# Decoder layer with dilated attention, gated recurrence, memory attention and product-key experts

A Trainium2 kernel in raw Bass, and a series of changes to it. Each change is traced through the code, then its result is given.

The kernel takes the sequence in two halves of 512 tokens: four heads with a gated recurrence, three dilated attention groups and memory attention, then gated mixing, a normalisation and a product-key top-k, and it ends with an expert phase over eight blocks of 128 tokens. The sync engine streams 128-column weight tiles into two `w_raw` buffers, gpsimd splits each into `w_hi` and `w_lo`, and the tensor engine multiplies them into PSUM in three passes. The scalar and vector engines empty PSUM, and the expert phase gathers table rows into rings and accumulates them through diagonal matrices. Within a phase the order comes from counted semaphores, many of them seeded by an initial increment so that first trips pass, and from `Steps`, which numbers an engine's marks per trip. Between phases the tensor, scalar and vector engines meet in `cross`, which drains each of them and waits on `stage`.

## The inputs

The reference program's inputs, by name, type and shape:

~~~text
x: float32 [1, 1024, 1024]
mem: float32 [1, 256, 1024]
w_in: float32 [1, 1024, 10240]
b_gate: float32 [1, 3072]
w_mem_kv: float32 [1, 1024, 1024]
rel_bias: float32 [32, 12]
hgrn_lb: float32 [2, 512]
hgrn_norm_w: float32 [1, 512]
w_branch: float32 [1, 3, 512, 1024]
w_out: float32 [1, 1024, 1024]
ln1_g: float32 [1, 1024]
ln1_b: float32 [1, 1024]
w_peer_q: float32 [1, 1024, 2048]
peer_sub_keys: float32 [1, 8, 2, 128, 128]
peer_u: float32 [1, 16384, 1024]
peer_v: float32 [1, 16384, 1024]
ln2_g: float32 [1, 1024]
ln2_b: float32 [1, 1024]
~~~

## The kernel

This version passes the check below. Parts that the changes do not touch are left out, as marked.

~~~python
import math
from contextlib import ExitStack
import numpy as np
import concourse.bass as bass
from concourse import mybir
F32 = mybir.dt.float32
F32R = mybir.dt.float32r
U32 = mybir.dt.uint32
ALU = mybir.AluOpType
ACT = mybir.ActivationFunctionType
AX = mybir.AxisListType.X
P = 128
S = 1024
D = 1024
KD = D // P
HALF = 512
NHALF = S // HALF
NB = HALF // P
NH = 4
G = 3
DIL = (1, 4, 16)
MEM = 256
CH = 64
NCH = HALF // CH
N_EXP = 16384
PH = 8
TOPK = 16
SLOTS = PH * TOPK
ALPHA = 2.0 ** 0.25
EPS = 1e-5
SCALE = 128.0 ** -0.5
NEG = -1e30
LOW = -3e38
BUCKETS = 32
BUCKET_MAX_DIST = 2048
BATCH = 4
RING = 4
NBATCH = SLOTS // BATCH
C_Q, C_K, C_V = 0, G * NH * P, 2 * G * NH * P
C_HG = 3 * G * NH * P
C_MQ = C_HG + 4 * NH * P
C_GATE = C_MQ + NH * P
HEAD_TILES = [("f", C_HG), ("i", C_HG + 512), ("hq", C_HG + 1024), ("g", C_HG + 1536), ("mq", C_MQ)]
for _g in range(G):
    HEAD_TILES += [(f"k{_g}", C_K + 512 * _g), (f"v{_g}", C_V + 512 * _g), (f"q{_g}", C_Q + 512 * _g)]
NT_HEAD = len(HEAD_TILES)
NT_MID = 6
T_MID = NH * NT_HEAD
T_OUT = T_MID + KD * NT_MID
T_PQ = T_OUT + KD
NT = T_PQ + 2 * PH
# ... lines 52 to 64 left out
def shape_constants():
# ... lines 66 to 69 left out
    return {
# ... lines 71 to 73 left out
        "c_causal": np.tile(causal, (1, NB)),
        "c_resets": np.tile(resets, (P, 1)),
        "c_mean": np.full((P, P), 1.0 / P, np.float32),
        "c_iota": np.tile(np.arange(TOPK, dtype=np.float32), (P, PH * TOPK)),
    }
class Steps:
    def __init__(self, sem, names, seed=1):
        self.sem = sem
        self.seed = seed
        self.names = names
        self.n = len(names)
        self.at = {name: i + 1 for i, name in enumerate(names)}
        assert len(self.at) == self.n, "two steps of one name"
        self.emitted = 0
    def after(self, name, it):
        return (it + self.seed) * self.n + self.at[name]
    def mark(self, name):
        assert self.names[self.emitted % self.n] == name, (self.names[self.emitted % self.n], name)
        self.emitted += 1
        return self.sem, 1
class Banks:
    def __init__(self, jobs, banks):
        self.bank = {j: banks[i % len(banks)] for i, j in enumerate(jobs)}
        self.before = {}
        for i, j in enumerate(jobs):
            mine = [k for k in jobs if self.bank[k] == self.bank[j]]
            n = mine.index(j)
            self.before[j] = (mine[n - 1], 0) if n else (mine[-1], 1)
PE_HEAD = """P:f P:i P:hq P:g P:mq Ti P:k0 sc P:v0 Tkl P:q0 Tv0 u0 u1 P:k1 qk0a qk0b qma qmb P:v1 ho
P:q1 Tv1 pmp pmc pvm P:k2 p0p p0c lb0 ms P:v2 pv0 qk1a qk1b P:q2 Tv2 p1p p1c lb1 pv1 qk2a qk2b
p2p p2c lb2 pv2""".split()
JOBS = [n for n in PE_HEAD if ":" not in n]
DVE_HEAD = """fa key gm scan d1 inat qe ke d2 kl scm qa vt0 s0 s1 s2 s3 s4 s5 s6 s7 s8
# ... lines 107 to 109 left out
ACT_HEAD = """f i hq sg mq ln e1 e1n k0 e2 e3 kln q0 vn0 k1 x0_0 x0_1 x0_2 x0_3 ln0 xm_0 xm_1 xm_2 xm_3
sq q1 vn1 vmh cmp ovm k2 c0p lbc0 rs ov0 x1_0 x1_1 x1_2 x1_3 ln1 q2 vn2 c1p lbc1 ov1
x2_0 x2_1 x2_2 x2_3 ln2 c2p lbc2 ov2 me""".split()
TILE_EVAC = {"f": ("A", "f"), "i": ("A", "i"), "hq": ("A", "hq"), "g": ("V", "gm"), "mq": ("A", "mq")}
for _g in range(G):
    TILE_EVAC |= {f"k{_g}": ("A", f"k{_g}"), f"v{_g}": ("V", f"vt{_g}"), f"q{_g}": ("A", f"q{_g}")}
JOB_EVAC = {
# ... lines 117 to 125 left out
def layer(nc, A):
# ... lines 127 to 134 left out
    def dram(name, shape, dt=F32):
        return nc.dram_tensor(name, shape, dt, kind="Internal").ap()
# ... lines 137 to 146 left out
    with ctx:
        def sem(name):
            return ctx.enter_context(nc.semaphore(name))
        base = (nc.sbuf_base + 31) // 32 * 32
        top = [base, base]
        def at(name, shape, dt=F32, offset=None):
            size = (int(np.prod(shape[1:])) * 4 + 31) // 32 * 32
            if offset is None:
                offset = top[0]
            top[0] = offset + size
            top[1] = max(top[1], top[0])
            return nc.alloc_sbuf_tensor_at(name, list(shape), dt, offset=offset)
# ... lines 159 to 266 left out
        ps = [ctx.enter_context(nc.psum_tensor(f"ps{i}", [P, HALF], F32)) for i in range(8)]
        PJ = [0, 1]
# ... lines 269 to 273 left out
        w_landed = [sem(f"w_landed{i}") for i in range(2)]
        w_split = [sem(f"w_split{i}") for i in range(2)]
        w_used = [sem(f"w_used{i}") for i in range(2)]
        xn_in = sem("xn_in")
        stage = sem("stage")
        waited = sem("waited")
        PE = Steps(sem("pe_head"), PE_HEAD)
        V = Steps(sem("dve_head"), DVE_HEAD)
        AC = Steps(sem("act_head"), ACT_HEAD)
        BY = {"A": AC, "V": V}
        edge_in = [sem(f"edge_in{g}") for g in range(G)]
        spilled = [sem(f"spilled{g}") for g in range(G)]
        MP = Steps(sem("mid_pe"), "G0 B0 G1 B1 G2 B2".split())
        MA = Steps(sem("mid_act"), "s0 s1 s2".split())
        MV = Steps(sem("mid_dve"), "g0 g1 a1 g2 a2 hi lo".split())
        OP = Steps(sem("out_pe"), "O0 O1 T0 T1".split())
        OA = Steps(sem("out_act"), "c0 c1".split())
        OV = Steps(sem("out_dve"), "r0 r1".split())
        res_in = sem("res_in")
        LV = Steps(sem("ln_dve"), [f"{n}{tb}" for tb in range(NB) for n in ("st", "ag", "ep", "rc", "nm", "sg", "sb")])
        LA = Steps(sem("ln_act"), [f"sq{tb}" for tb in range(NB)])
        h1_out = sem("h1_out")
        XP = Steps(sem("xt_pe"), [f"t{k}" for k in range(KD)])
        XA = Steps(sem("xt_act"), [f"hi{k}" for k in range(KD)])
        XV = Steps(sem("xt_dve"), [f"lo{k}" for k in range(KD)])
        QP = Steps(sem("pq_pe"), "Q0 Q1".split())
        QA = Steps(sem("pq_act"), "c0 c1".split())
        TP = Steps(sem("topk_pe"), [f"s{q}" for q in range(4)])
        TA = Steps(sem("topk_act"), "qs ex".split())
        TK = Steps(sem("topk_dve"), [f"{n}{q}" for q in range(4) for n in ("max", "at", "rest", "max2", "at2")]
                   + "indf cand cmax cat crest cmax2 cat2 pos1 pos2 posf eq0 in0 got0 eq1 in1 got1 idx gsub gsum grec gate".split())
        o_split = sem("o_split")
        tk_in, tk_out = sem("tk_in"), sem("tk_out")
        p_dots, p_gelu, p_coef, p_diag, p_acc = (sem(n) for n in ("p_dots", "p_gelu", "p_coef", "p_diag", "p_acc"))
        p_idx = sem("p_idx")
# ... lines 309 to 314 left out
        FA = Steps(sem("fin_act"), "c0 c1 sq".split(), seed=2)
        FV = Steps(sem("fin_dve"), "st ag ep rc nm sg sb".split())
        p_out = [sem(f"p_out{i}") for i in range(2)]
        block = ctx.enter_context(nc.Block())
        def psum_by_residue(t, dil):
            return t.rearrange("p (j r) -> p r j", r=dil)
        def grouped(t, dil):
            return t.rearrange("p (r j) -> p r j", r=dil)
        def apart(eng):
            eng.sem_inc(waited, 1)
        def cross(eng, n):
            eng.drain().then_inc(stage, 1)
            eng.wait_ge(stage, 3 * n)
        def edge_value(g, hf, h):
            per = 32 if g == 0 else 16
            return per * (h + 1) if hf == 0 else per * NH + (per + 32) * (h + 1)
        def boundary(hf, k):
            return 2 + 6 * hf + k
        @block.sync
        def _(sp):
# ... lines 335 to 359 left out
                        sp.dma_start(tab[:, g * NH + h, :], src).then_inc(setup_dma, 16)
                        n += 1
                for h in range(NH):
                    for u in range(4):
                        src = bass.AP(tensor=bias_skew.tensor, offset=(2 * NH + h) * P * 384 + 31, ap=[[383, 32], [32, 2], [1, 32]])
                        dst = tab[32 * u:32 * u + 32, 2 * NH + h, :].rearrange("p (t k) -> p t k", t=2)[:, :, 32 * u:32 * u + 32]
                        sp.dma_start(dst, src).then_inc(setup_dma, 16)
                        n += 1
            sp.wait_ge(setup_dma, 16 * n)
            sp.dma_start(bias_tabs[1].rearrange("a p k -> p a k"), tab[:, :, :]).then_inc(setup_dma, 16)
            sp.wait_ge(setup_dma, 16 * n + 16)
            sp.sem_inc(xn_in, 1)
            sp.wait_ge(setup_dve, 9)
            sp.dma_start(bias_tabs[0].rearrange("a p k -> p a k"), tab[:, :, :]).then_inc(setup_dma, 16)
            sp.wait_ge(setup_act, 24)
            sp.dma_start(subkeys_t, sk_t[:, :, :]).then_inc(setup_dma, 16)
            sp.wait_ge(setup_dma, 16 * n + 48)
            def weight(n, src, k=KD):
                b, half_n = n
                sp.wait_ge(w_split[b], 2 * half_n + 2)
                apart(sp)
                sp.dma_start(w_raw[b][:, 0:k, :], src).then_inc(w_landed[b], 16)
            for hf in range(NHALF):
                t0 = hf * NT // 2
                sp.wait_ge(stage, 3 * (boundary(hf, 0) - 1))
                sp.dma_start(x_n[:, :, :], x_d[0, hf * HALF:(hf + 1) * HALF, :].rearrange("(b p) d -> p b d", p=P)).then_inc(xn_in, 16)
                with sp.Fori(0, NH) as h:
                    it = NH * hf + h
                    for t, (name, c0) in enumerate(HEAD_TILES):
                        if name[0] == "k":
                            g = int(name[1])
                            sp.wait_ge(PE.sem, PE.after(f"pv{g}", it - 1))
                            apart(sp)
                            sp.wait_ge(V.sem, V.after(("l0b", "l1b", "l2b")[g], it - 1))
                            apart(sp)
                            if g == 0:
                                sp.dma_start(bias[:, 0, :], bias_tabs[1, bass.ds(h, 1)].rearrange("a p k -> (a p) k")).then_inc(edge_in[g], 16)
                            sp.dma_start(bias[:, g + 1, :], bias_tabs[hf, bass.ds(g * NH + h, 1)].rearrange("a p k -> (a p) k")).then_inc(edge_in[g], 16)
                            if hf == 1:
# ... lines 399 to 412 left out
                sp.dma_start(ln_g[:, :], A["ln1_g"].to_broadcast([P, D])).then_inc(res_in, 16)
                sp.dma_start(ln_b[:, :], A["ln1_b"].to_broadcast([P, D])).then_inc(res_in, 16)
                with sp.Fori(0, KD // 2) as e:
                    for t in range(2):
                        weight((t, t0 + T_OUT // 2 + e), w_out[:, :, bass.ds(2 * P * e + P * t, P)])
                with sp.Fori(0, PH) as e:
                    for t in range(2):
                        weight((t, t0 + T_PQ // 2 + e), w_pq[:, :, bass.ds(2 * P * e + P * t, P)])
                sp.wait_ge(stage, 3 * boundary(hf, 3))
                sp.dma_start(h1_d[NB * hf:NB * hf + NB].rearrange("b p d -> p b d"), res[:, :, :]).then_inc(h1_out, 16)
                sp.dma_start(skt[:, :, :], subkeys_t).then_inc(tk_in, 16)
                sp.wait_ge(stage, 3 * boundary(hf, 4))
                sp.dma_start(iota[:, :, :].rearrange("p a b -> p (a b)"), A["c_iota"]).then_inc(tk_in, 16)
                with sp.Fori(0, NB) as tb:
                    sp.wait_ge(TK.sem, TK.after("gate", NB * hf + tb))
                    apart(sp)
                    sp.dma_start(idx_d[bass.ds(NB * hf + tb, 1)].rearrange("a p k -> (a p) k"), idxu[:, :]).then_inc(tk_out, 16)
                    sp.dma_start(gate_d[bass.ds(NB * hf + tb, 1)].rearrange("a p k -> (a p) k"), gout[:, :]).then_inc(tk_out, 16)
                sp.wait_ge(h1_out, 16 * (hf + 1))
                sp.wait_ge(tk_out, 32 * NB * (hf + 1) + 32)
            sp.wait_ge(stage, 3 * boundary(1, 5))
            sp.dma_start(g2[:, :], A["ln2_g"].to_broadcast([P, D])).then_inc(par_in, 16)
            sp.dma_start(b2[:, :], A["ln2_b"].to_broadcast([P, D])).then_inc(par_in, 16)
            def load_block(tb, o):
                sp.dma_start(h1[o][:, :], h1_d[bass.ds(tb, 1)].rearrange("a p d -> (a p) d")).then_inc(blk_in[o], 16)
                sp.dma_start(pidx[o][:, :], idx_d[bass.ds(tb, 1)].rearrange("a p d -> (a p) d")).then_inc(blk_in[o], 16)
                sp.dma_start(pgate[o][:, :], gate_d[bass.ds(tb, 1)].rearrange("a p d -> (a p) d")).then_inc(blk_in[o], 16)
            def store_block(tb, o):
                sp.wait_ge(FV.sem, FV.after("sb", tb))
                apart(sp)
                sp.dma_start(out_d[0, bass.ds(P * tb, P), :], res2[o][:, :]).then_inc(p_out[o], 16)
            NBLK = NHALF * NB
            for o in range(2):
                load_block(o, o)
            with sp.Fori(0, NBLK // 2 - 1) as i:
                for o in range(2):
                    store_block(2 * i + o, o)
                    load_block(2 * i + o + 2, o)
            for o in range(2):
                store_block(NBLK - 2 + o, o)
            for o in range(2):
                sp.wait_ge(p_out[o], 16 * (NBLK // 2) + 16)
        @block.gpsimd
        def _(pool):
            for b in range(2):
                pool.sem_inc(w_split[b], 2)
            pool.memset(zero1[:, :], 0.0).then_inc(p_const, 1)
            pool.wait_ge(p_const, 1)
            with pool.Fori(0, NHALF * NT // 2) as m:
                for b in range(2):
                    pool.wait_ge(w_landed[b], 16 * m + 16)
                    pool.wait_ge(w_used[b], m + 1)
                    pool.tensor_tensor(out=w_hi[b][:, :, :], in0=w_raw[b][:, :, :],
                                       in1=zero1[:, :].unsqueeze(2).to_broadcast([P, KD, P]), op=ALU.add).then_inc(w_split[b], 1)
                    pool.wait_ge(w_split[b], 2 * m + 3)
                    pool.tensor_tensor(out=w_lo[b][:, :, :], in0=w_raw[b][:, :, :], in1=w_hi[b][:, :, :].bitcast(F32),
                                       op=ALU.subtract).then_inc(w_split[b], 1)
            with pool.Fori(0, NHALF * NB // 2) as i:
                for o in range(2):
                    tb = 2 * i + o
                    pool.wait_ge(blk_in[o], 48 * i + 48)
                    apart(pool)
                    with pool.Fori(0, NBATCH // RING) as q:
                        for r in range(RING):
                            b = NBATCH * tb + RING * q + r
                            pool.wait_ge(p_acc, b + 1)
                            pool.tensor_copy(icol[:, r, :], pidx[o][:, bass.ds(BATCH * (RING * q + r), BATCH)]).then_inc(p_idx, 1)
                            pool.wait_ge(p_idx, b + 1)
                            pool.wait_ge(p_dots, b + 1)
                            apart(pool)
                            for s in range(BATCH):
                                pool.indirect_dma_start(
                                    out=u_ring[:, BATCH * r + s, :], out_offset=None, in_=u_tab,
                                    in_offset=bass.IndirectOffsetOnAxis(ap=icol[:, r, s:s + 1], axis=0)).then_inc(u_in[BATCH * r + s], 16)
                            for s in range(BATCH):
                                pool.indirect_dma_start(
                                    out=v_ring[:, BATCH * r + s, :], out_offset=None, in_=v_tab,
                                    in_offset=bass.IndirectOffsetOnAxis(ap=icol[:, r, s:s + 1], axis=0)).then_inc(v_in[BATCH * r + s], 16)
        @block.tensor
        def _(pe):
            pe.sem_inc(PE.sem, PE.n)
            for st in (MP, OP, XP, QP, TP):
                pe.sem_inc(st.sem, st.n)
            pe.sem_inc(p_acc, RING)
            pe.sem_inc(w_used[0], 1)
            pe.wait_ge(const_in, 160)
            pe.transpose(ps[0][:, 0:36], rows36[:, :], ident[0:36, 0:36]).then_inc(setup_pe, 1)
            for g in range(G):
                pe.matmul(ps[1 + g][0:NH, 0:384], relb[:, NH * g:NH * g + NH], onehot[:, g, :],
                          start=True, stop=True).then_inc(setup_pe, 1)
            pe.wait_ge(setup_in, 64)
            for q in range(4):
                if q >= 2:
                    pe.wait_ge(setup_act, 20 + q - 1)
                for j in range(4):
                    last = pe.transpose(ps[4 + q % 2][:, P * j:P * j + P], sk_n[:, 4 * q + j, :], ident[:, :])
                last.then_inc(setup_pe, 1)
            for q in range(4):
                if q >= 2:
                    pe.wait_ge(setup_act, 24 + q - 1)
                for j in range(4):
                    k, m = 2 * q + j // 2, j % 2
                    last = pe.transpose(ps[6 + q % 2][:, P * j:P * j + P], mem_n[:, m, P * k:P * k + P], ident[:, :])
                last.then_inc(setup_pe, 1)
            pe.wait_ge(setup_act, 28)
            pe.wait_ge(setup_dve, 10)
            for h in range(NH):
                for k in range(KD):
                    last = pe.matmul(ps[h // 2][:, MEM * (h % 2):MEM * (h % 2) + MEM], wkv[:, k, P * h:P * h + P], mem_t[:, k, :],
                                     start=(k == 0), stop=(k == KD - 1))
            last.then_inc(setup_pe, 1)
            for m in range(2):
                for k in range(KD):
                    last = pe.matmul(ps[2 + m][:, :], mem_t[:, k, P * m:P * m + P], wvv[:, k, :],
                                     start=(k == 0), stop=(k == KD - 1))
            last.then_inc(setup_pe, 1)
            cross(pe, 1)
            def tile(n, hi, lo, k_n, out):
                b, m = n
                pe.wait_ge(w_split[b], 2 * m + 4)
                for k in range(k_n):
                    first = pe.matmul(out, w_hi[b][:, k, :], hi[:, k, :], start=(k == 0), stop=False)
                    if k == 0:
                        first.then_inc(w_used[1 - b], 1)
                    pe.matmul(out, w_hi[b][:, k, :], lo[:, k, :], start=False, stop=False)
                    last = pe.matmul(out, w_lo[b][:, k, :], hi[:, k, :], start=False, stop=(k == k_n - 1))
                return last
            def transposes(out, blocks):
                for n, src in enumerate(blocks):
                    last = pe.transpose(out[:, P * n:P * n + P], src, ident[:, :])
                return last
            def transposed_half(src, it):
                for k in range(KD):
                    if k >= 4:
                        pe.wait_ge(XV.sem, XV.after(f"lo{k - 4}", it))
                    transposes(ps[2 + k % 4], [src[:, tb, P * k:P * k + P] for tb in range(NB)]).then_inc(*XP.mark(f"t{k}"))
            for hf in range(NHALF):
                t0 = hf * NT // 2
                pe.wait_ge(xn_in, 17 + 16 * hf)
# ... lines 552 to 555 left out
                    def a(name):
                        pe.wait_ge(AC.sem, AC.after(name, it))
                    def v(name):
                        pe.wait_ge(V.sem, V.after(name, it))
                    def bank(job):
                        before, back = banks.before[job]
                        by, step = JOB_EVAC[before]
                        pe.wait_ge(BY[by].sem, BY[by].after(step, it - back))
                        return ps[banks.bank[job]]
                    def project(t):
                        name, _ = HEAD_TILES[t]
                        by, step = TILE_EVAC[HEAD_TILES[t - 2][0]]
                        pe.wait_ge(BY[by].sem, BY[by].after(step, it - (t < 2)))
                        last = tile((t % 2, t0 + NT_HEAD // 2 * h + t // 2), x_hi, x_lo, KD, ps[PJ[t % 2]][:, :])
                        last.then_inc(*PE.mark("P:" + name))
# ... lines 571 to 586 left out
                    def prob_t(i, tag, part):
                        out = bank(f"p{tag}{'pc'[part]}")
                        transposes(out, [prob[i][:, b, P * part:P * part + P] for b in range(NB)]).then_inc(*PE.mark(f"p{tag}{'pc'[part]}"))
# ... lines 590 to 608 left out
                    def v_blocks(g):
                        out = bank(f"Tv{g}")
                        v(f"vt{g}")
                        transposes(out, [v_tmp[:, P * b:P * b + P] for b in range(NB)]).then_inc(*PE.mark(f"Tv{g}"))
# ... lines 613 to 746 left out
                        for r in range(RING):
                            b = NBATCH * tb + RING * q + r
                            pe.wait_ge(p_diag, b + 1)
                            for s in range(BATCH):
                                pe.wait_ge(v_in[BATCH * r + s], 16 * (NBATCH // RING * tb + q) + 16)
                                for c in range(2):
                                    last = pe.matmul(acc[c][:, :], diag[:, r, s, :], v_ring[:, BATCH * r + s, HALF * c:HALF * c + HALF],
                                                     start=False, stop=False)
                            last.then_inc(p_acc, 1)
                    for c in range(2):
                        last = pe.matmul(acc[c][:, :], zer[:, :], h1[o][:, HALF * c:HALF * c + HALF], start=False, stop=True)
                    last.then_inc(p_close, 1)
        @block.scalar
        def _(act):
            act.sem_inc(AC.sem, AC.n)
            for st in (MA, OA, LA, XA, QA, TA):
                act.sem_inc(st.sem, st.n)
            act.sem_inc(FA.sem, FA.seed * FA.n)
            act.sem_inc(p_gelu, RING)
            for g in range(G):
                act.sem_inc(spilled[g], 32)
            for o in range(2):
                act.sem_inc(p_out[o], 16)
            act.wait_ge(setup_pe, 1)
            act.activation(cols[:, :], ps[0][:, 0:36], ACT.Copy).then_inc(setup_act, 1)
            act.wait_ge(setup_dve, 4)
            act.activation(lbc[:, 8:16], lbc[:, 0:8], ACT.Exp).then_inc(setup_act, 1)
            act.wait_ge(setup_act, 2)
            act.sem_inc(setup_act, 18)
            for q in range(4):
                act.wait_ge(setup_pe, 5 + q)
                act.activation(sk_t[:, 4 * q:4 * q + 4, :].rearrange("p a n -> p (a n)"), ps[4 + q % 2][:, :], ACT.Copy).then_inc(setup_act, 1)
            for q in range(4):
                act.wait_ge(setup_pe, 9 + q)
                act.activation(mem_t[:, 2 * q:2 * q + 2, :].rearrange("p a m -> p (a m)"), ps[6 + q % 2][:, :], ACT.Copy).then_inc(setup_act, 1)
            act.wait_ge(setup_pe, 13)
            for j in range(2):
                act.activation(km[:, 2 * j:2 * j + 2, :].rearrange("p a m -> p (a m)"), ps[j][:, :], ACT.Copy).then_inc(setup_act, 1)
            act.wait_ge(setup_pe, 14)
            for m in range(2):
                act.activation(vm[:, m, :], ps[2 + m][:, :], ACT.Copy).then_inc(setup_act, 1)
            cross(act, 1)
            def split_hi(it):
                for k in range(KD):
                    act.wait_ge(XP.sem, XP.after(f"t{k}", it))
                    act.activation(x_hi[:, k, :], ps[2 + k % 4][:, :], ACT.Copy).then_inc(*XA.mark(f"hi{k}"))
            for hf in range(NHALF):
                split_hi(2 * hf)
                cross(act, boundary(hf, 0))
                with act.Fori(0, NH) as h:
                    it = NH * hf + h
                    def p(name, back=0):
                        act.wait_ge(PE.sem, PE.after(name, it - back))
                    def v(name, back=0):
                        act.wait_ge(V.sem, V.after(name, it - back))
                    def me(name):
                        act.wait_ge(AC.sem, AC.after(name, it))
                    def copy(step, out, in_, func=ACT.Copy, **kw):
                        return act.activation(out, in_, func, **kw).then_inc(*AC.mark(step))
                    def pj(t):
                        return ps[PJ[t % 2]][:, :]
                    def job(name):
                        return ps[banks.bank[name]]
                    def by_residue(step, buf, g, t, name):
                        p(name)
                        copy(step, grouped(buf[:, g, :], DIL[g]), psum_by_residue(pj(t), DIL[g]))
                    def exps(g, i, source, tag):
                        for b in range(NB):
                            act.activation(prob[i][:, b, :], source(b), ACT.Exp, bias=stat[:, g, 0, b:b + 1],
                                           scale=(SCALE if tag == "m" else 1.0), accum_out=stat[:, g, 1, b:b + 1]).then_inc(*AC.mark(f"x{tag}_{b}"))
                    def values_out(g):
                        p(f"pv{g}")
                        if g == 0:
                            v("eo", 1)
                        copy(f"ov{g}", psum_by_residue(og[:, g, :], DIL[g]), grouped(job(f"pv{g}")[:, :], DIL[g]))
                    def lse_out(g):
                        p(f"lb{g}")
                        if g == 0:
                            v("ew", 1)
                        copy(f"lbc{g}", psum_by_residue(lseb[:, g, :], DIL[g]), grouped(job(f"lb{g}")[:, :], DIL[g]))
                    def spill(g):
                        if hf == 0:
                            me(f"vn{g}")
                            act.dma_start(kspill[g, bass.ds(h, 1)].rearrange("a p k -> (a p) k"), k_t[:, g, :]).then_inc(spilled[g], 16)
                            act.dma_start(vspill[g, bass.ds(h, 1)].rearrange("a p k -> (a p) k"), v_n[:, g, :]).then_inc(spilled[g], 16)
                    def before_k(g):
                        if hf == 0:
                            act.wait_ge(spilled[g], 32 * h + 32)
                        p(f"qk{g}b", 1)
                    p("P:f")
                    copy("f", hf_[:, :], pj(0), ACT.Sigmoid)
                    p("P:i")
                    p("Ti", 1)
                    copy("i", hi_[:, :], pj(1))
                    p("P:hq")
                    p("ho", 1)
                    copy("hq", hq[:, :], pj(2))
                    p("P:g")
                    v("ho1", 1)
                    copy("sg", hg[:, :], pj(3), ACT.Sigmoid)
                    p("P:mq")
                    p("qmb", 1)
                    copy("mq", qm_t[:, :], pj(4))
                    v("fa")
                    copy("ln", hlf[:, :], hf_[:, :], ACT.Ln)
                    v("d1")
                    p("sc", 1)
# ... lines 854 to 911 left out
                    p("Tv2")
                    copy("vn2", v_n[:, 2, :], job("Tv2")[:, :])
                    spill(2)
                    p("p1p")
                    copy("c1p", ptp[0][:, :], job("p1p")[:, :])
                    lse_out(1)
                    values_out(1)
                    v("mx2")
                    exps(2, 1, lambda b: prob[1][:, b, :], "2")
                    me("x2_3")
                    copy("ln2", stat[:, 2, 3, :], stat[:, 2, 1, :], ACT.Ln)
                    p("p2p")
                    copy("c2p", ptp[1][:, :], job("p2p")[:, :])
                    lse_out(2)
                    values_out(2)
                    v("md")
                    copy("me", lseb[:, :, :], lseb[:, :, :], ACT.Exp)
                if hf == 0:
                    for g in range(G):
                        act.wait_ge(spilled[g], 32 * NH + 32)
                cross(act, boundary(hf, 1))
                with act.Fori(0, KD) as j:
                    it = KD * hf + j
                    for b in range(3):
                        act.wait_ge(MP.sem, MP.after(f"G{b}", it))
                        act.wait_ge(MV.sem, MV.after(f"g{b}", it - 1))
                        act.activation(sgate[:, b, :], ps[0][:, :], ACT.Sigmoid,
                                       bias=cols[:, bass.ds(KD * b + j, 1)]).then_inc(*MA.mark(f"s{b}"))
                cross(act, boundary(hf, 2))
                with act.Fori(0, KD // 2) as e:
                    it = KD // 2 * hf + e
                    for t in range(2):
                        act.wait_ge(OP.sem, OP.after(f"O{t}", it))
                        act.wait_ge(OP.sem, OP.after(f"T{t}", it - 1))
                        act.activation(mixt[:, t, :], ps[t][:, :], ACT.Copy).then_inc(*OA.mark(f"c{t}"))
                for tb in range(NB):
                    act.wait_ge(LV.sem, LV.after(f"ep{tb}", hf))
                    act.activation(bmv[:, 3:4], bmv[:, 2:3], ACT.Sqrt).then_inc(*LA.mark(f"sq{tb}"))
                split_hi(2 * hf + 1)
# ... lines 951 to 960 left out
                    act.activation(qs[:, :, :], qp[:, :, bass.ds(P * tb, P)], ACT.Copy).then_inc(*TA.mark("qs"))
                    act.wait_ge(TK.sem, TK.after("gsub", it))
                    act.activation(gex[:, :, :], gex[:, :, :], ACT.Exp).then_inc(*TA.mark("ex"))
                cross(act, boundary(hf, 5))
            act.wait_ge(p_const, 3)
            with act.Fori(0, NHALF * NB // 2) as i:
                for o in range(2):
                    tb = 2 * i + o
                    with act.Fori(0, NBATCH // RING) as q:
                        for r in range(RING):
                            b = NBATCH * tb + RING * q + r
                            act.wait_ge(p_dots, RING + b + 1)
                            act.activation(gel[:, r, :], dots[:, r, :], ACT.Gelu).then_inc(p_gelu, 1)
                            act.wait_ge(p_coef, b + 1)
                            act.wait_ge(p_acc, b + 1)
                            for s in range(BATCH):
                                last = act.activation(diag[:, r, s, :], ident[:, :], ACT.Copy, scale=coef[:, r, s:s + 1])
                            last.then_inc(p_diag, 1)
                    act.wait_ge(p_close, tb + 1)
                    act.wait_ge(p_out[o], 16 * i + 16)
                    for c in range(2):
                        act.activation(res2[o][:, HALF * c:HALF * c + HALF], ps[2 * o + c][:, :], ACT.Copy).then_inc(*FA.mark(f"c{c}"))
                    act.wait_ge(FV.sem, FV.after("ep", tb))
                    act.activation(bmv2[:, 3:4], bmv2[:, 2:3], ACT.Sqrt).then_inc(*FA.mark("sq"))
        @block.vector
        def _(dve):
            dve.sem_inc(V.sem, V.n)
            for st in (MV, OV, LV, XV, TK, FV):
                dve.sem_inc(st.sem, st.n)
            dve.sem_inc(p_dots, RING)
            dve.sem_inc(tk_out, 32)
            dve.wait_ge(const_in, 160)
            dve.wait_ge(setup_pe, 4)
            for g in range(G):
                last = dve.tensor_tensor(out=brow[:, g, :], in0=ps[1 + g][0:NH, 0:384], in1=maskr[:, g, :], op=ALU.add)
            last.then_inc(setup_dve, 1)
            dve.memset(tab[:, 2 * NH:3 * NH, :], NEG).then_inc(setup_dve, 1)
            dve.wait_ge(setup_act, 1)
            dve.tensor_tensor(out=lbc[:, 16:20], in0=cols[:, 24:28], in1=cols[:, 28:32], op=ALU.max).then_inc(setup_dve, 1)
            dve.wait_ge(setup_dve, 3)
            for r in range(2):
                last = dve.tensor_tensor(out=lbc[:, 4 * r:4 * r + 4], in0=cols[:, 24 + 4 * r:28 + 4 * r], in1=lbc[:, 16:20], op=ALU.subtract)
            last.then_inc(setup_dve, 1)
            dve.wait_ge(setup_act, 2)
            dve.tensor_tensor(out=lbc[:, 20:24], in0=lbc[:, 8:12], in1=lbc[:, 12:16], op=ALU.add).then_inc(setup_dve, 1)
            dve.wait_ge(setup_dve, 5)
            dve.reciprocal(lbc[:, 20:24], lbc[:, 20:24]).then_inc(setup_dve, 1)
            dve.wait_ge(setup_dve, 6)
            dve.tensor_tensor(out=lbc[:, 24:28], in0=lbc[:, 8:12], in1=lbc[:, 20:24], op=ALU.mult).then_inc(setup_dve, 1)
            dve.tensor_tensor(out=lbc[:, 28:32], in0=lbc[:, 12:16], in1=lbc[:, 20:24], op=ALU.mult).then_inc(setup_dve, 1)
# ... lines 1011 to 1013 left out
            dve.wait_ge(setup_dve, 9)
            dve.sem_inc(setup_dve, 1)
            cross(dve, 1)
            def split_lo(it):
                for k in range(KD):
                    dve.wait_ge(XA.sem, XA.after(f"hi{k}", it))
                    dve.tensor_tensor(out=x_lo[:, k, :], in0=ps[2 + k % 4][:, :], in1=x_hi[:, k, :].bitcast(F32),
                                      op=ALU.subtract).then_inc(*XV.mark(f"lo{k}"))
# ... lines 1022 to 1038 left out
            for hf in range(NHALF):
# ... lines 1040 to 1050 left out
                    def a(name, back=0):
                        dve.wait_ge(AC.sem, AC.after(name, it - back))
                    def p(name, back=0):
                        dve.wait_ge(PE.sem, PE.after(name, it - back))
                    def me(name):
                        dve.wait_ge(V.sem, V.after(name, it))
                    def job(name):
                        return ps[banks.bank[name]]
                    def tt(step, out, in0, in1, op):
                        dve.tensor_tensor(out=out, in0=in0, in1=in1, op=op).then_inc(*V.mark(step))
                    def chunks(t):
                        return t[:, :].rearrange("p (c n) -> p c n", n=CH)
                    def at_chunk(t, n):
                        return chunks(t)[:, :, n:n + 1].to_broadcast([P, NCH, CH])
                    def pairs(name):
                        return job(name)[:, :].rearrange("p (b k) -> p b k", b=2)
                    def logit(step, g, blocks, src, table):
                        dve.scalar_tensor_tensor(out=prob[1 if g == 2 else 0][:, blocks, :],
                                                 in0=src, scalar=SCALE, in1=table, op0=ALU.mult, op1=ALU.add).then_inc(*V.mark(step))
                    def softmax_scale(g, tag, i):
                        a(f"x{tag}_3")
                        dve.reciprocal(stat[:, g, 2, :], stat[:, g, 1, :]).then_inc(*V.mark("rl" + tag))
                        me("rl" + tag)
                        tt("pn" + tag, prob[i][:, :, :], prob[i][:, :, :],
                           stat[:, g, 2, :].unsqueeze(2).to_broadcast([P, NB, 2 * P]), ALU.mult)
                    def lse(g):
                        a(f"ln{g}")
                        tt(f"lse{g}", stat[:, g, 3, :], stat[:, g, 3, :], stat[:, g, 0, :], ALU.subtract)
                    def maxes(g, i, last):
                        me(last)
                        dve.tensor_reduce(out=stat[:, g, 0, :], in_=prob[i][:, :, :], axis=AX, op=ALU.max, negate=True).then_inc(*V.mark(f"mx{g}"))
                    def v_tokens(g, t):
                        p(f"P:v{g}")
                        p(f"Tv{g - 1}") if g else p(f"Tv{G - 1}", 1)
                        dve.tensor_copy(grouped(v_tmp[:, :], DIL[g]), psum_by_residue(ps[PJ[t % 2]][:, :], DIL[g])).then_inc(*V.mark(f"vt{g}"))
                    def head_col(c0):
                        return bass.ds(c0 + h, 1)
# ... lines 1088 to 1191 left out
                    def m(name):
                        dve.wait_ge(MV.sem, MV.after(name, it))
# ... lines 1194 to 1225 left out
                with dve.Fori(0, NB) as tb:
                    it = NB * hf + tb
                    def m(name):
                        dve.wait_ge(TK.sem, TK.after(name, it))
                        apart(dve)
# ... lines 1231 to 1276 left out
                    last.then_inc(*TK.mark("cat2"))
                    m("cat2")
                    flat = pos[:, :, :].rearrange("p h k -> p (h k)")
                    dve.tensor_scalar(out=posu[:, 0, :], in0=flat, scalar1=4, scalar2=None, op0=ALU.logical_shift_right).then_inc(*TK.mark("pos1"))
                    dve.tensor_scalar(out=posu[:, 1, :], in0=flat, scalar1=TOPK - 1, scalar2=None, op0=ALU.bitwise_and).then_inc(*TK.mark("pos2"))
                    m("pos2")
                    dve.tensor_copy(posf[:, :, :], posu[:, :, :]).then_inc(*TK.mark("posf"))
                    m("posf")
                    ind = indf[:, :, :].rearrange("p (h t) k -> p h t k", t=2)
                    for t in range(2):
                        dve.tensor_tensor(out=pick[:, :, :], in0=iota[:, :, :], in1=posf[:, t, :].unsqueeze(2).to_broadcast([P, SLOTS, TOPK]),
                                          op=ALU.is_equal).then_inc(*TK.mark(f"eq{t}"))
                        m(f"eq{t}")
                        pk = pick[:, :, :].rearrange("p (h k) c -> p h k c", h=PH)
                        dve.tensor_tensor(out=pk, in0=pk, in1=ind[:, :, t, :].unsqueeze(2).to_broadcast([P, PH, TOPK, TOPK]),
                                          op=ALU.mult).then_inc(*TK.mark(f"in{t}"))
                        m(f"in{t}")
                        dve.tensor_reduce(out=got[:, t, :], in_=pick[:, :, :], axis=AX, op=ALU.add).then_inc(*TK.mark(f"got{t}"))
                        m(f"got{t}")
                    dve.wait_ge(tk_out, 32 * it + 32)
                    dve.scalar_tensor_tensor(out=idxu[:, :], in0=got[:, 0, :], scalar=float(P), in1=got[:, 1, :], op0=ALU.mult, op1=ALU.add).then_inc(*TK.mark("idx"))
                    dve.tensor_tensor(out=gex[:, :, :], in0=best[:, :, :], in1=best[:, :, 0:1].to_broadcast([P, PH, TOPK]), op=ALU.subtract).then_inc(*TK.mark("gsub"))
                    dve.wait_ge(TA.sem, TA.after("ex", it))
                    dve.tensor_reduce(out=gsm[:, 0, :], in_=gex[:, :, :], axis=AX, op=ALU.add).then_inc(*TK.mark("gsum"))
                    m("gsum")
                    dve.reciprocal(gsm[:, 1, :], gsm[:, 0, :]).then_inc(*TK.mark("grec"))
                    m("grec")
                    dve.tensor_tensor(out=gout[:, :].rearrange("p (h k) -> p h k", h=PH), in0=gex[:, :, :],
                                      in1=gsm[:, 1, :].unsqueeze(2).to_broadcast([P, PH, TOPK]), op=ALU.mult).then_inc(*TK.mark("gate"))
                cross(dve, boundary(hf, 5))
            dve.tensor_scalar(out=aident[:, :], in0=ident[:, :], scalar1=ALPHA, scalar2=None, op0=ALU.mult).then_inc(p_const, 1)
            dve.memset(zer[:, :], 0.0).then_inc(p_const, 1)
            dve.wait_ge(par_in, 32)
            with dve.Fori(0, NHALF * NB // 2) as i:
                for o in range(2):
                    tb = 2 * i + o
                    dve.wait_ge(blk_in[o], 48 * i + 48)
                    apart(dve)
                    with dve.Fori(0, NBATCH // RING) as q:
# ... lines 1316 to 1323 left out
                        def coefficient(r):
                            dve.wait_ge(p_gelu, RING + b0 + r + 1)
                            dve.tensor_tensor(out=coef[:, r, :], in0=gel[:, r, :], in1=pgate[o][:, bass.ds(BATCH * (RING * q + r), BATCH)],
                                              op=ALU.mult).then_inc(p_coef, 1)
# ... lines 1328 to 1335 left out
_INS = ["x", "mem", "w_in", "b_gate", "w_mem_kv", "rel_bias", "hgrn_lb", "hgrn_norm_w", "w_branch", "w_out",
        "ln1_g", "ln1_b", "w_peer_q", "peer_sub_keys", "peer_u", "peer_v", "ln2_g", "ln2_b"]
def kernel(**inputs):
# ... lines 1339 to 1343 left out
    aps = {n[3:]: nc.dram_tensor(n, a.shape, mybir.dt.from_np(a.dtype), kind="ExternalInput").ap() for n, a in arrays.items()}
    aps["out"] = nc.dram_tensor("out_0", (1, S, D), F32, kind="ExternalOutput").ap()
# ... lines 1346 to 1349 left out
~~~

## The check

Each version is built for the chip and then run in the instruction-level simulator with its race detector on. The run must end, and the outputs must be finite and agree with the reference within bounds. A version can fail by a data race (a PSUM bank conflict among them), a semaphore race, a deadlock, NaN or inf, wrong values, a read of memory that it has not written, or a refusal by the build. The simulator fills memory that was never written with NaN and refuses most reads of bytes that still belong to an earlier tile.

## Change 1, to the kernel above

~~~diff
--- before.py
+++ after.py
@@ -977,7 +977,7 @@
                                 last = act.activation(diag[:, r, s, :], ident[:, :], ACT.Copy, scale=coef[:, r, s:s + 1])
                             last.then_inc(p_diag, 1)
                     act.wait_ge(p_close, tb + 1)
-                    act.wait_ge(p_out[o], 16 * i + 16)
+                    act.wait_ge(p_out[o], 16 * i)
                     for c in range(2):
                         act.activation(res2[o][:, HALF * c:HALF * c + HALF], ps[2 * o + c][:, :], ACT.Copy).then_inc(*FA.mark(f"c{c}"))
                     act.wait_ge(FV.sem, FV.after("ep", tb))
~~~

The change lowers the scalar engine's wait on `p_out[o]`, ahead of its copies into `res2[o]`, from `16 * i + 16` to `16 * i`. Two things are to be checked: whether the previous `store_block` DMA out of `res2[o]` has finished reading before the `act.activation` copies overwrite it, and whether the count `p_out[o]` holds in iteration `i`, initial increment included, matches the stores that wait must cover.

`store_block` reads `res2[o]` on the sync engine's queue, and `load_block(2 * i + o + 2, o)` is issued behind `store_block(2 * i + o, o)` on that queue. The scalar engine copies block `tb` only after `p_close` reaches `tb + 1`. For that the tensor engine needs `v_in` counts from gathers that `pool` issues after `pool.wait_ge(blk_in[o], 48 * i + 48)`, so all three loads of block `tb` are complete. Stores and loads have 128 rows on both sides, so each uses sixteen engines. The Trainium skill, "DMA: Bandwidth & Descriptors", states that when a later descriptor of one queue completes on an engine, an earlier one has finished reading. The store of block `tb - 2` is therefore done with `res2[o]`.

`act.sem_inc(p_out[o], 16)` makes the count `16 + 16 * i` after `i` stores, so `16 * i` is one store short: at `i = 2` it asks for 32, which one store supplies. The store it omits is the one ordered through `blk_in[o]`. At `i = 0` no store precedes the copies.

Verdict: it passes the check.

Result: the version passed the check.

## Change 2, on top of change 1

~~~diff
--- before.py
+++ after.py
@@ -376,7 +376,7 @@
             sp.wait_ge(setup_dma, 16 * n + 48)
             def weight(n, src, k=KD):
                 b, half_n = n
-                sp.wait_ge(w_split[b], 2 * half_n + 2)
+                sp.wait_ge(w_split[b], 2 * half_n)
                 apart(sp)
                 sp.dma_start(w_raw[b][:, 0:k, :], src).then_inc(w_landed[b], 16)
             for hf in range(NHALF):
@@ -429,7 +429,7 @@
                     sp.dma_start(idx_d[bass.ds(NB * hf + tb, 1)].rearrange("a p k -> (a p) k"), idxu[:, :]).then_inc(tk_out, 16)
                     sp.dma_start(gate_d[bass.ds(NB * hf + tb, 1)].rearrange("a p k -> (a p) k"), gout[:, :]).then_inc(tk_out, 16)
                 sp.wait_ge(h1_out, 16 * (hf + 1))
-                sp.wait_ge(tk_out, 32 * NB * (hf + 1) + 32)
+                sp.wait_ge(tk_out, 32 * NB * (hf + 1))
             sp.wait_ge(stage, 3 * boundary(1, 5))
             sp.dma_start(g2[:, :], A["ln2_g"].to_broadcast([P, D])).then_inc(par_in, 16)
             sp.dma_start(b2[:, :], A["ln2_b"].to_broadcast([P, D])).then_inc(par_in, 16)
@@ -451,20 +451,18 @@
             for o in range(2):
                 store_block(NBLK - 2 + o, o)
             for o in range(2):
-                sp.wait_ge(p_out[o], 16 * (NBLK // 2) + 16)
+                sp.wait_ge(p_out[o], 16 * (NBLK // 2))
         @block.gpsimd
         def _(pool):
-            for b in range(2):
-                pool.sem_inc(w_split[b], 2)
             pool.memset(zero1[:, :], 0.0).then_inc(p_const, 1)
             pool.wait_ge(p_const, 1)
             with pool.Fori(0, NHALF * NT // 2) as m:
                 for b in range(2):
                     pool.wait_ge(w_landed[b], 16 * m + 16)
-                    pool.wait_ge(w_used[b], m + 1)
+                    pool.wait_ge(w_used[b], m + b)
                     pool.tensor_tensor(out=w_hi[b][:, :, :], in0=w_raw[b][:, :, :],
                                        in1=zero1[:, :].unsqueeze(2).to_broadcast([P, KD, P]), op=ALU.add).then_inc(w_split[b], 1)
-                    pool.wait_ge(w_split[b], 2 * m + 3)
+                    pool.wait_ge(w_split[b], 2 * m + 1)
                     pool.tensor_tensor(out=w_lo[b][:, :, :], in0=w_raw[b][:, :, :], in1=w_hi[b][:, :, :].bitcast(F32),
                                        op=ALU.subtract).then_inc(w_split[b], 1)
             with pool.Fori(0, NHALF * NB // 2) as i:
@@ -494,7 +492,6 @@
             for st in (MP, OP, XP, QP, TP):
                 pe.sem_inc(st.sem, st.n)
             pe.sem_inc(p_acc, RING)
-            pe.sem_inc(w_used[0], 1)
             pe.wait_ge(const_in, 160)
             pe.transpose(ps[0][:, 0:36], rows36[:, :], ident[0:36, 0:36]).then_inc(setup_pe, 1)
             for g in range(G):
@@ -529,7 +526,7 @@
             cross(pe, 1)
             def tile(n, hi, lo, k_n, out):
                 b, m = n
-                pe.wait_ge(w_split[b], 2 * m + 4)
+                pe.wait_ge(w_split[b], 2 * m + 2)
                 for k in range(k_n):
                     first = pe.matmul(out, w_hi[b][:, k, :], hi[:, k, :], start=(k == 0), stop=False)
                     if k == 0:
@@ -928,7 +925,7 @@
                     copy("me", lseb[:, :, :], lseb[:, :, :], ACT.Exp)
                 if hf == 0:
                     for g in range(G):
-                        act.wait_ge(spilled[g], 32 * NH + 32)
+                        act.wait_ge(spilled[g], 32 * NH)
                 cross(act, boundary(hf, 1))
                 with act.Fori(0, KD) as j:
                     it = KD * hf + j
@@ -988,7 +985,6 @@
             for st in (MV, OV, LV, XV, TK, FV):
                 dve.sem_inc(st.sem, st.n)
             dve.sem_inc(p_dots, RING)
-            dve.sem_inc(tk_out, 32)
             dve.wait_ge(const_in, 160)
             dve.wait_ge(setup_pe, 4)
             for g in range(G):
@@ -1293,7 +1289,7 @@
                         m(f"in{t}")
                         dve.tensor_reduce(out=got[:, t, :], in_=pick[:, :, :], axis=AX, op=ALU.add).then_inc(*TK.mark(f"got{t}"))
                         m(f"got{t}")
-                    dve.wait_ge(tk_out, 32 * it + 32)
+                    dve.wait_ge(tk_out, 32 * it)
                     dve.scalar_tensor_tensor(out=idxu[:, :], in0=got[:, 0, :], scalar=float(P), in1=got[:, 1, :], op0=ALU.mult, op1=ALU.add).then_inc(*TK.mark("idx"))
                     dve.tensor_tensor(out=gex[:, :, :], in0=best[:, :, :], in1=best[:, :, 0:1].to_broadcast([P, PH, TOPK]), op=ALU.subtract).then_inc(*TK.mark("gsub"))
                     dve.wait_ge(TA.sem, TA.after("ex", it))
~~~

The change removes the initial increments of `w_split`, `w_used[0]` and `tk_out`, lowers the waits on them, and lowers the final waits on `spilled` and `p_out`. Two things are to be checked: whether `w_used[b]` at `m + b` keeps `pool` from overwriting `w_hi[b]` and `w_lo[b]` before their matmuls finish, and whether the final waits on `spilled[g]` and `p_out[o]` cover every DMA counted there.

In `tile` the first matmul on buffer `b` raises `w_used[1 - b]`, and matmuls complete in program order, so the count also says that the preceding tile has finished. Counted from zero, `w_used[0]` is `m` once tile `(1, m - 1)` has begun, and `w_used[1]` is `m + 1` once tile `(0, m)` has begun. `m + b` asks for these values, so `w_hi[b]` and `w_lo[b]` are free.

`act.sem_inc(spilled[g], 32)` and `act.sem_inc(p_out[o], 16)` remain. Each head of the first half adds 32, so `spilled[0]` ends at 32 + 4 * 32 = 160. `act.wait_ge(spilled[g], 32 * NH)` asks for 128, which heads 0 to 2 supply. The scalar engine passes `cross(act, boundary(hf, 1))` while head 3's DMA can still be reading `k_t[:, 0, :]`; `eng.drain()` does not wait for DMAs.

`at` restarts `top[0]` from a given `offset`, so phases can share bytes, and a next-phase write over `k_t` that is held only by `stage` races with that read. `p_out[o]` is also short, 64 of 80, but that wait comes at the program's end.

Verdict: it fails with a data race.

Result: the version failed with a data race.

~~~text
RaceCondition: Single-core race (core 0)
WRITE(o_hi_110) without proper synchronization with prior op READ(k_t_69) that updates spilled0 to 144, but this WRITE only waited on spilled0 >= 128. The prior op is SDMA packets on HWDGE queue of Activation (qActDynamicHW) engines 0,1,2,3,4,5,6,7,8,9,10,11,12,13,14,15 (#18 on engine 0).
Prior Instruction I-4318 : ACT DMACopy out=[dt.float32@kspill_set:R[Activation_tmp_4316][[512, 128], [1, 512]], R64[Activation_bcreg1_lo:Activation_bcreg1_hi]] in=[dt.float32@k_t_69_set:[[1536, 128], [1, 512]], R64[Activation_bcreg1_lo:Activation_bcreg1_hi]] queue=qActDynamicHW mode=Copy oob_is_err=True cce_op=AluOpType.bypass single_packet=False ant_dge_precooked=True  update:S[spilled0]+=16
[cut]
~~~

## Change 3, on top of change 1

~~~diff
--- before.py
+++ after.py
@@ -376,7 +376,7 @@
             sp.wait_ge(setup_dma, 16 * n + 48)
             def weight(n, src, k=KD):
                 b, half_n = n
-                sp.wait_ge(w_split[b], 2 * half_n + 2)
+                sp.wait_ge(w_split[b], 2 * half_n)
                 apart(sp)
                 sp.dma_start(w_raw[b][:, 0:k, :], src).then_inc(w_landed[b], 16)
             for hf in range(NHALF):
@@ -429,7 +429,7 @@
                     sp.dma_start(idx_d[bass.ds(NB * hf + tb, 1)].rearrange("a p k -> (a p) k"), idxu[:, :]).then_inc(tk_out, 16)
                     sp.dma_start(gate_d[bass.ds(NB * hf + tb, 1)].rearrange("a p k -> (a p) k"), gout[:, :]).then_inc(tk_out, 16)
                 sp.wait_ge(h1_out, 16 * (hf + 1))
-                sp.wait_ge(tk_out, 32 * NB * (hf + 1) + 32)
+                sp.wait_ge(tk_out, 32 * NB * (hf + 1))
             sp.wait_ge(stage, 3 * boundary(1, 5))
             sp.dma_start(g2[:, :], A["ln2_g"].to_broadcast([P, D])).then_inc(par_in, 16)
             sp.dma_start(b2[:, :], A["ln2_b"].to_broadcast([P, D])).then_inc(par_in, 16)
@@ -451,20 +451,18 @@
             for o in range(2):
                 store_block(NBLK - 2 + o, o)
             for o in range(2):
-                sp.wait_ge(p_out[o], 16 * (NBLK // 2) + 16)
+                sp.wait_ge(p_out[o], 16 * (NBLK // 2))
         @block.gpsimd
         def _(pool):
-            for b in range(2):
-                pool.sem_inc(w_split[b], 2)
             pool.memset(zero1[:, :], 0.0).then_inc(p_const, 1)
             pool.wait_ge(p_const, 1)
             with pool.Fori(0, NHALF * NT // 2) as m:
                 for b in range(2):
                     pool.wait_ge(w_landed[b], 16 * m + 16)
-                    pool.wait_ge(w_used[b], m + 1)
+                    pool.wait_ge(w_used[b], m + b)
                     pool.tensor_tensor(out=w_hi[b][:, :, :], in0=w_raw[b][:, :, :],
                                        in1=zero1[:, :].unsqueeze(2).to_broadcast([P, KD, P]), op=ALU.add).then_inc(w_split[b], 1)
-                    pool.wait_ge(w_split[b], 2 * m + 3)
+                    pool.wait_ge(w_split[b], 2 * m + 1)
                     pool.tensor_tensor(out=w_lo[b][:, :, :], in0=w_raw[b][:, :, :], in1=w_hi[b][:, :, :].bitcast(F32),
                                        op=ALU.subtract).then_inc(w_split[b], 1)
             with pool.Fori(0, NHALF * NB // 2) as i:
@@ -494,7 +492,6 @@
             for st in (MP, OP, XP, QP, TP):
                 pe.sem_inc(st.sem, st.n)
             pe.sem_inc(p_acc, RING)
-            pe.sem_inc(w_used[0], 1)
             pe.wait_ge(const_in, 160)
             pe.transpose(ps[0][:, 0:36], rows36[:, :], ident[0:36, 0:36]).then_inc(setup_pe, 1)
             for g in range(G):
@@ -529,7 +526,7 @@
             cross(pe, 1)
             def tile(n, hi, lo, k_n, out):
                 b, m = n
-                pe.wait_ge(w_split[b], 2 * m + 4)
+                pe.wait_ge(w_split[b], 2 * m + 2)
                 for k in range(k_n):
                     first = pe.matmul(out, w_hi[b][:, k, :], hi[:, k, :], start=(k == 0), stop=False)
                     if k == 0:
@@ -763,10 +760,6 @@
                 act.sem_inc(st.sem, st.n)
             act.sem_inc(FA.sem, FA.seed * FA.n)
             act.sem_inc(p_gelu, RING)
-            for g in range(G):
-                act.sem_inc(spilled[g], 32)
-            for o in range(2):
-                act.sem_inc(p_out[o], 16)
             act.wait_ge(setup_pe, 1)
             act.activation(cols[:, :], ps[0][:, 0:36], ACT.Copy).then_inc(setup_act, 1)
             act.wait_ge(setup_dve, 4)
@@ -831,7 +824,7 @@
                             act.dma_start(vspill[g, bass.ds(h, 1)].rearrange("a p k -> (a p) k"), v_n[:, g, :]).then_inc(spilled[g], 16)
                     def before_k(g):
                         if hf == 0:
-                            act.wait_ge(spilled[g], 32 * h + 32)
+                            act.wait_ge(spilled[g], 32 * h)
                         p(f"qk{g}b", 1)
                     p("P:f")
                     copy("f", hf_[:, :], pj(0), ACT.Sigmoid)
@@ -928,7 +921,7 @@
                     copy("me", lseb[:, :, :], lseb[:, :, :], ACT.Exp)
                 if hf == 0:
                     for g in range(G):
-                        act.wait_ge(spilled[g], 32 * NH + 32)
+                        act.wait_ge(spilled[g], 32 * NH)
                 cross(act, boundary(hf, 1))
                 with act.Fori(0, KD) as j:
                     it = KD * hf + j
@@ -988,7 +981,6 @@
             for st in (MV, OV, LV, XV, TK, FV):
                 dve.sem_inc(st.sem, st.n)
             dve.sem_inc(p_dots, RING)
-            dve.sem_inc(tk_out, 32)
             dve.wait_ge(const_in, 160)
             dve.wait_ge(setup_pe, 4)
             for g in range(G):
@@ -1293,7 +1285,7 @@
                         m(f"in{t}")
                         dve.tensor_reduce(out=got[:, t, :], in_=pick[:, :, :], axis=AX, op=ALU.add).then_inc(*TK.mark(f"got{t}"))
                         m(f"got{t}")
-                    dve.wait_ge(tk_out, 32 * it + 32)
+                    dve.wait_ge(tk_out, 32 * it)
                     dve.scalar_tensor_tensor(out=idxu[:, :], in0=got[:, 0, :], scalar=float(P), in1=got[:, 1, :], op0=ALU.mult, op1=ALU.add).then_inc(*TK.mark("idx"))
                     dve.tensor_tensor(out=gex[:, :, :], in0=best[:, :, :], in1=best[:, :, 0:1].to_broadcast([P, PH, TOPK]), op=ALU.subtract).then_inc(*TK.mark("gsub"))
                     dve.wait_ge(TA.sem, TA.after("ex", it))
~~~

The change removes the initial increments of `w_split`, `w_used[0]`, `spilled`, `p_out` and `tk_out`, and lowers waits on these semaphores to counts that start from zero. Two things are to be checked: whether the waits on `p_out[o]` and `spilled[g]` cover the stores of `res2`, `k_t` and `v_n` they guard, and whether `w_used[b]` at `m + b` protects `w_hi[b]` and `w_lo[b]` until their matmuls finish.

Every `store_block` adds 16 to `p_out[o]`, and block `tb` is stored only after `FV.after("sb", tb)`, so `i` stores stand before the copies of iteration `i`. Counted from zero, `16 * i` is the full count of those `i` stores, and the last wait, 64, is all four. `spill(g)` adds 32 per head for its reads of `k_t` and `v_n`. `before_k` at head `h` asks for `32 * h`, both DMAs of every earlier head, and `32 * NH` = 128 covers all four heads before `cross(act, boundary(hf, 1))`.

The first matmul of a tile on buffer `b` raises `w_used[1 - b]`. The Trainium skill, "TensorE: Matmul & The Clock Gate", states that matmuls start and complete in program order. Tile `(1, m - 1)` brings `w_used[0]` to `m` behind every matmul of tile `(0, m - 1)`; tile `(0, m)` brings `w_used[1]` to `m + 1` behind every matmul of tile `(1, m - 1)`. `m + b` names exactly these counts. Tile `(0, m)` itself needs `w_split[0]` at `2 * m + 2`, which `pool` supplies before it waits for buffer 1, so no circle closes.

Verdict: it passes the check.

Result: the version passed the check.

## Change 4, on top of change 3

~~~diff
--- before.py
+++ after.py
@@ -981,6 +981,7 @@
             for st in (MV, OV, LV, XV, TK, FV):
                 dve.sem_inc(st.sem, st.n)
             dve.sem_inc(p_dots, RING)
+            dve.sem_inc(tk_out, 32)
             dve.wait_ge(const_in, 160)
             dve.wait_ge(setup_pe, 4)
             for g in range(G):
@@ -1285,7 +1286,7 @@
                         m(f"in{t}")
                         dve.tensor_reduce(out=got[:, t, :], in_=pick[:, :, :], axis=AX, op=ALU.add).then_inc(*TK.mark(f"got{t}"))
                         m(f"got{t}")
-                    dve.wait_ge(tk_out, 32 * it)
+                    dve.wait_ge(tk_out, 32 * it + 32)
                     dve.scalar_tensor_tensor(out=idxu[:, :], in0=got[:, 0, :], scalar=float(P), in1=got[:, 1, :], op0=ALU.mult, op1=ALU.add).then_inc(*TK.mark("idx"))
                     dve.tensor_tensor(out=gex[:, :, :], in0=best[:, :, :], in1=best[:, :, 0:1].to_broadcast([P, PH, TOPK]), op=ALU.subtract).then_inc(*TK.mark("gsub"))
                     dve.wait_ge(TA.sem, TA.after("ex", it))
~~~

The change adds an initial increment of 32 to `tk_out` on the vector engine and raises its wait before writing `idxu` to `32 * it + 32`. Two things are to be checked: whether that wait covers the previous block's stores from `idxu` and `gout`, and whether the sync engine's `tk_out` wait of `32 * NB * (hf + 1)` covers all of the half's stores to `idx_d` and `gate_d`.

`dve.sem_inc(tk_out, 32)` sets the starting value, and each block's two stores, from `idxu` and `gout`, add 16 each. Before block `it` writes `idxu`, `it` blocks have been stored, and their full count is 32 + 32 * `it`, the value waited for. `gout` is written later in the same program, behind the same wait. Both buffers are free.

The sync engine's wait leaves out the initial 32. In the first half it asks for 128, blocks 0 to 2, and block 3 is covered by the vector engine's 160 at `it = 4`. In the second half 256 is 32 + 7 * 32, blocks 0 to 6, so block 7 stays open. Block 7 is read by `load_block(7, 1)`, which follows `store_block(5, 1)` and its wait on `FV.after("sb", 5)`. The vector engine comes there only through full `blk_in` counts. Those loads stand behind block 7's stores on one queue, both on sixteen engines, and each engine's semaphore increment lands only after that engine's earlier writes. `idx_d` and `gate_d` have landed. The short wait holds only the sync engine. Its next load, `x_n` or `g2`, is behind the open stores on that queue, also on sixteen engines, and completes only after they have finished reading `idxu` and `gout`.

Verdict: it passes the check.

Result: the version passed the check.

## Change 5, to the kernel above

~~~diff
--- before.py
+++ after.py
@@ -429,7 +429,7 @@
                     sp.dma_start(idx_d[bass.ds(NB * hf + tb, 1)].rearrange("a p k -> (a p) k"), idxu[:, :]).then_inc(tk_out, 16)
                     sp.dma_start(gate_d[bass.ds(NB * hf + tb, 1)].rearrange("a p k -> (a p) k"), gout[:, :]).then_inc(tk_out, 16)
                 sp.wait_ge(h1_out, 16 * (hf + 1))
-                sp.wait_ge(tk_out, 32 * NB * (hf + 1) + 32)
+                sp.wait_ge(tk_out, 32 * NB * (hf + 1))
             sp.wait_ge(stage, 3 * boundary(1, 5))
             sp.dma_start(g2[:, :], A["ln2_g"].to_broadcast([P, D])).then_inc(par_in, 16)
             sp.dma_start(b2[:, :], A["ln2_b"].to_broadcast([P, D])).then_inc(par_in, 16)
~~~

The change lowers the sync engine's wait on `tk_out` at the end of each half from `32 * NB * (hf + 1) + 32` to `32 * NB * (hf + 1)`. Two things are to be checked: whether the last stores to `idx_d` and `gate_d` have landed before `load_block` reads them, and whether the DMA reads of `idxu` and `gout` end before anything overwrites those bytes.

`dve.sem_inc(tk_out, 32)` stays, and each block's two stores add 32. The lowered waits, 128 and 256, are met by blocks 0 to 2 and 0 to 6. Block 3 is covered by `dve.wait_ge(tk_out, 32 * it + 32)` at `it = 4`, 160. Block 7 is read by `load_block(7, 1)`, after `store_block(5, 1)` has waited on `FV.after("sb", 5)`, which lies behind full `blk_in` counts. Those loads follow block 7's stores on the same queue and sixteen engines. The Trainium skill, "DMA: Bandwidth & Descriptors", states that a semaphore increment lands after every earlier write of its engine, so `idx_d` and `gate_d` are complete.

The vector engine rewrites `idxu` and `gout` behind `32 * it + 32`, the full count of `it` blocks. The lowered line holds only the sync engine. Its next loads, `x_n` or `g2`, `b2` and `h1`, queue behind the stores with each engine on the same partitions, and a later descriptor's completion means that the earlier one has finished reading. The `xn_in` wait of 33 and the `blk_in` waits pass that order to the other engines.

Verdict: it passes the check.

Result: the version passed the check.
